# A change to a kernel

A Trainium2 kernel in Tile. Each change is traced through the code before it is run; then its result is given, and at the end why.

## The inputs

From the reference program:

~~~python
D_MODEL = 1024
BATCH = 1
SEQ = 512
DEPTH = 1
A_HEADS = 8
A_KV_HEADS = 2
A_HEAD_DIM = 64
WINDOW = 128
BLOCK = 128
B_HEADS = 8
B_NOPE_DIM = 64
B_ROPE_DIM = 32
B_V_DIM = 64
B_Q_RANK = 768
B_KV_RANK = 256
ROPE_THETA = 10000.0
N_GROUPS = 4
EXPERTS_PER_GROUP = 8
N_EXPERTS = N_GROUPS * EXPERTS_PER_GROUP
EXPERT_FF = 256
TOP_K_IN_GROUP = 2
LN_EPS = 1e-5
RMS_EPS = 1e-6
DEEPNORM_ALPHA = (2 * DEPTH) ** 0.25
DEEPNORM_BETA = (8 * DEPTH) ** -0.25
A_Q_COLS = A_HEADS * A_HEAD_DIM
A_KV_COLS = A_KV_HEADS * A_HEAD_DIM
A_WIDTH = A_HEADS * A_HEAD_DIM
B_WIDTH = B_HEADS * B_V_DIM
MIX_WIDTH = A_WIDTH + B_WIDTH
IN_SPLITS = (A_Q_COLS,
             A_Q_COLS + A_KV_COLS,
             A_Q_COLS + 2 * A_KV_COLS,
             A_Q_COLS + 2 * A_KV_COLS + B_Q_RANK,
             A_Q_COLS + 2 * A_KV_COLS + B_Q_RANK + B_KV_RANK)
IN_COLS = A_Q_COLS + 2 * A_KV_COLS + B_Q_RANK + B_KV_RANK + B_ROPE_DIM
NEG_BIG = -1e30
_drawn_inputs = setup_inputs
def setup_inputs(seed: int = 0) -> dict:
    key = jax.random.key(seed)
    ks = jax.random.split(key, 26)
    L, D = DEPTH, D_MODEL
    f32 = jnp.float32
    def nrm(k, shape, scale):
        return jax.random.normal(k, shape, f32) * scale
    offs = jax.random.randint(ks[1], (BATCH, 1), 0, 4096, dtype=jnp.int32)
    positions = jnp.arange(SEQ, dtype=jnp.int32)[None, :] + offs
    return {
        "x": nrm(ks[0], (BATCH, SEQ, D), 1.0),
        "positions": positions,
        "ln_emb_g": 1.0 + nrm(ks[2], (D,), 0.02),
        "ln_emb_b": nrm(ks[3], (D,), 0.02),
        "w_in": nrm(ks[4], (L, D, IN_COLS), D ** -0.5),
        "a_sink": nrm(ks[5], (L, A_HEADS), 1.0),
        "q_a_norm_g": 1.0 + nrm(ks[6], (L, B_Q_RANK), 0.02),
        "w_q_b": nrm(ks[7], (L, B_Q_RANK, B_HEADS * (B_NOPE_DIM + B_ROPE_DIM)), B_Q_RANK ** -0.5),
        "kv_a_norm_g": 1.0 + nrm(ks[8], (L, B_KV_RANK), 0.02),
        "w_kv_b": nrm(ks[9], (L, B_KV_RANK, B_HEADS * (B_NOPE_DIM + B_V_DIM)), B_KV_RANK ** -0.5),
        "out_norm_a_g": 1.0 + nrm(ks[10], (L, A_WIDTH), 0.02),
        "out_norm_b_g": 1.0 + nrm(ks[11], (L, B_WIDTH), 0.02),
        "w_out": nrm(ks[12], (L, MIX_WIDTH, D), MIX_WIDTH ** -0.5 * DEEPNORM_BETA),
        "ln_attn_g": 1.0 + nrm(ks[13], (L, D), 0.02),
        "ln_attn_b": nrm(ks[14], (L, D), 0.02),
        "w_group": nrm(ks[15], (L, D, N_GROUPS), D ** -0.5),
        "b_group": nrm(ks[16], (L, N_GROUPS), 0.01),
        "w_expert": nrm(ks[17], (L, D, N_EXPERTS), D ** -0.5),
        "b_expert": nrm(ks[18], (L, N_EXPERTS), 0.01),
        "w_gate": nrm(ks[19], (L, N_EXPERTS, D, EXPERT_FF), D ** -0.5),
        "w_up": nrm(ks[20], (L, N_EXPERTS, D, EXPERT_FF), D ** -0.5),
        "w_down": nrm(ks[21], (L, N_EXPERTS, EXPERT_FF, D), EXPERT_FF ** -0.5 * DEEPNORM_BETA),
        "ln_ffn_g": 1.0 + nrm(ks[22], (L, D), 0.02),
        "ln_ffn_b": nrm(ks[23], (L, D), 0.02),
    }
def setup_inputs(seed=0):
    import zlib
    import numpy as np
    out = dict(_drawn_inputs(seed))
    spreads = {}
    factors = {'a_sink': 8.0,
     'q_a_norm_g': 5.322,
     'kv_a_norm_g': 4.053,
     'out_norm_a_g': 42.89,
     'out_norm_b_g': 45.474,
     'b_group': 27.894,
     'b_expert': 8.0,
     'ln_ffn_g': 22.529,
     'ln_ffn_b': 23.212}
    for name, (base, spread) in spreads.items():
        noise = np.random.default_rng([zlib.crc32(name.encode()), seed]).standard_normal(out[name].shape)
        drawn = base * np.exp(spread * noise) if base else spread * noise
        out[name] = __import__('jax').numpy.asarray(drawn.astype(out[name].dtype))
    for name, factor in factors.items():
        out[name] = (out[name] * factor).astype(out[name].dtype)
    return out
~~~

## The kernel

This version passes the check below. Parts that the changes do not touch are left out, as marked.

~~~python
from collections import deque
from contextlib import ExitStack
import numpy as np
import concourse.bass as bass
import concourse.bacc as bacc
import concourse.tile as tile
from concourse.bass import ds
from concourse import mybir
from concourse.bass_utils import run_bass_kernel_spmd
F32 = mybir.dt.float32
F32R = mybir.dt.float32r
BF16 = mybir.dt.bfloat16
I32 = mybir.dt.int32
AF = mybir.ActivationFunctionType
ALU = mybir.AluOpType
AX = mybir.AxisListType
P = 128
S = 512
D = 1024
NT = S // P
NK = D // P
H = 8
NE = 32
FF = 256
CAP = 64
NCOMB = 2
LN_EPS = 1e-5
RMS_EPS = 1e-6
ALPHA = 2.0 ** 0.25
BIG = 1e30
C_ID = 0
C_IOTA = C_ID + 128
C_TOK = C_IOTA + CAP
C_DESC = C_TOK + NT
C_CAPS = C_DESC + NE
C_KEEP = C_CAPS + 7
C_MASK = C_KEEP
C_TRI = C_MASK + 384
C_INVA = C_TRI + 128
C_INVB = C_INVA + 32
C_N = C_INVB + 16
# ... lines 42 to 57 left out
def f32v(ap):
    return ap.bitcast(F32)
def build(tc, A, out, dbg=None):
    nc = tc.nc
    V, SC, PO, PE, SY = nc.vector, nc.scalar, nc.gpsimd, nc.tensor, nc.sync
    top = ExitStack()
    def pool(stack, name, bufs=1, side="left", space=None):
        if space is None:
            return stack.enter_context(tc.tile_pool(name=name, bufs=bufs, side=side, reuse_waits="tile"))
        return stack.enter_context(tc.tile_pool(name=name, bufs=bufs, space=space, reuse_waits="tile"))
    def dump(name, ap):
        if dbg is not None and name in dbg:
            SY.dma_start(out=dbg[name], in_=ap)
    yd = nc.dram_tensor("moe_rows", (2 * S, D), F32, kind="Internal").ap()
    side = deque()
    def tick(width=1):
        for g in list(side)[:width]:
            try:
                next(g)
            except StopIteration:
                side.remove(g)
    with top:
# ... lines 80 to 82 left out
        z = [hp.tile([P, D], F32, name=f"z{t}") for t in range(NT)]
        Mb = [hp.tile([P, NE], BF16, name=f"Mb{t}") for t in range(NT)]
        cnti = hp.tile([P, NE // 2 + 1], I32, name="cnti")
        cmb = [hp.tile([P, NE, 3], F32R, name=f"cmb{t}") for t in range(NT)]
        posm = [hp.tile([P, NE], F32, name=f"posm{t}") for t in range(NT)]
        m1 = pool(top, "m1")
        qall = m1.tile([P, NT, H, P], F32R, name="qall", tag="gu2")
        kall = m1.tile([P, 2, 2, S], F32R, name="kall", tag="dn2")
        vas = ExitStack()
        vap = pool(vas, "va")
        va0 = vap.tile([P, NT, P], F32, name="va0")
# ... lines 94 to 100 left out
        cst = cp.tile([P, C_KEEP], F32, name="cst")
        xs = []
        def load_x(t):
            x_ = lp.tile([P, D], F32, name="xt", bufs=3)
            for i in range(2):
                SY.dma_start(out=x_[:, 512 * i:512 * i + 512], in_=A["x"][0, t * P:(t + 1) * P, 512 * i:512 * i + 512])
            xs.append(x_)
        def bvec(pl, src, n, name):
            t = pl.tile([P, n], F32, name=name)
            SY.dma_start(out=t, in_=src.partition_broadcast(P))
            return t
# ... lines 112 to 114 left out
        SY.dma_start(out=cst, in_=A["cst"][:, :C_KEEP])
        def chunk_load(pieces):
            n = sum(w for _, w in pieces)
            hs = []
            for kk in range(2):
                wf = wp.tile([P, 4, 512], F32, name="wf", bufs=2)
# ... lines 121 to 126 left out
                wh = wp.tile([P, 4, 512], F32R, name="wh", bufs=2)
                wl = wp.tile([P, 4, 512], F32R, name="wl", bufs=2)
# ... lines 129 to 136 left out
        mhalf = cp.tile([P, 4], F32, name="mhalf")
        V.memset(mhalf, -0.5)
        def rsqrt(dst, src, mul, eps, post=None):
            n = dst.shape[-1]
            t = small.tile([P, n], F32, name="rsq_t")
            V.tensor_scalar(t, src, mul, eps, ALU.mult, ALU.add)
            if post is None:
                PO.tensor_tensor(dst, t, mhalf[:, :n], ALU.pow)
            else:
                t2 = small.tile([P, n], F32, name="rsq_t2")
                PO.tensor_tensor(t2, t, mhalf[:, :n], ALU.pow)
                V.tensor_scalar(dst, t2, post, None, ALU.mult)
        def ln_stats(src):
            st = small.tile([P, 2, 6], F32, name="ln_st")
            for i in range(2):
                V.bn_stats(st[:, i, :], src[:, 512 * i:512 * i + 512])
            mv = small.tile([P, 2], F32, name="ln_mv")
            V.bn_aggr(mv, st.rearrange("p a b -> p (a b)"))
            rs = small.tile([P, 1], F32, name="ln_rs")
            rsqrt(rs, mv[:, 1:2], 1.0, LN_EPS)
            return mv, rs
        def layer_norm(src, dst, g, b, tmp, parts=1):
            mv, rs = ln_stats(src)
            w = D // parts
            for i in range(parts):
                sl = slice(w * i, w * i + w)
                V.scalar_tensor_tensor(tmp[:, sl], src[:, sl], mv[:, 0:1], g[:, sl], ALU.subtract, ALU.mult)
                V.scalar_tensor_tensor(dst[:, sl], tmp[:, sl], rs, b[:, sl], ALU.mult, ALU.add)
        def split(src, hi, lo, ev=None):
            SC.copy(hi, src)
            (ev or V).tensor_tensor(lo, src, f32v(hi), ALU.subtract)
        def mm3(ps, ah, al, bh, bl, first, last):
            PE.matmul(ps, ah, bh, start=first, stop=False)
            PE.matmul(ps, ah, bl, start=False, stop=False)
            PE.matmul(ps, al, bh, start=False, stop=last)
        t1s = ExitStack()
        ps = pool(t1s, "ps", bufs=1, space=bass.MemoryType.PSUM)
        def pmm():
            return ps.tile([P, 512], F32, name="pmm", bufs=2)
        def pwo():
            return ps.tile([P, 512], F32, name="pwo", bufs=2)
        def ptr(dt=F32):
            return ps.tile([P, 512], dt, name="ptr", bufs=2)
        def pac():
            return ps.tile([P, 512], F32, name="pac", bufs=1)
        sidet = [["psd"], 0]
        def psd():
            sidet[1] += 1
            tag = sidet[0][sidet[1] % len(sidet[0])]
            return ps.tile([P, 512], F32, name="psd", tag=tag, bufs=2 if tag in ("ptr", "pmm") else 1)
        flip = [0]
        def pproj():
            flip[0] += 1
            return pwo() if flip[0] % 2 else pmm()
        hth = hpl.tile([P, NK, S], F32R, name="hth")
        htl = hpl.tile([P, NK, S], F32R, name="htl")
        chunks = []
        for t in range(NT):
# ... lines 195 to 198 left out
            tmp = lp.tile([P, D], F32, name="lnt")
# ... lines 200 to 213 left out
        cst2 = tp.tile([P, C_N - C_INVA], F32, name="cst2")
        SY.dma_start(out=cst2, in_=A["cst"][:, C_INVA:])
        posi = tp.tile([P, NT], I32, name="posi")
        SY.dma_start(out=posi, in_=A["positions"][0].rearrange("(t p) -> p t", p=P))
        posf = tp.tile([P, NT], F32, name="posf")
        V.tensor_copy(posf, posi)
        NF = 48
        ang = tp.tile([P, NT, NF], F32, name="ang")
# ... lines 222 to 224 left out
        kf = tp.tile([P, NT, NF], F32, name="kf")
        MAGIC = 12582912.0
# ... lines 227 to 235 left out
        hpi = tp.tile([P, 1], F32, name="hpi")
        V.memset(hpi, float(np.pi / 2))
        sn = tp.tile([P, NT, NF], F32, name="sn")
        cs = tp.tile([P, NT, NF], F32, name="cs")
        SC.activation(sn, ang, AF.Sin)
        V.scalar_tensor_tensor(ang, ang, -1.0, ang, ALU.mult, ALU.max)
        SC.activation(cs, ang, AF.Sin, bias=hpi, scale=-1.0)
        def rope_tab(o, n, mul, nm):
            ct = cqp.tile([P, NT, 2, n], F32, name=f"ct{nm}")
            st = cqp.tile([P, NT, 2, n], F32, name=f"st{nm}")
            for j in range(2):
                V.tensor_scalar(ct[:, :, j, :], cs[:, :, o:o + n], mul, None, ALU.mult)
                V.tensor_scalar(st[:, :, j, :], sn[:, :, o:o + n], mul if j else -mul, None, ALU.mult)
            return ct, st
# ... lines 250 to 252 left out
        def rope(dst, src, tab, t, nh, n, scr, scale=None):
            ct, st = tab
            w = 2 * n
            t1 = scr.tile([P, nh, w], F32, name="rp1")
            t2 = scr.tile([P, nh, w], F32, name="rp2")
# ... lines 258 to 273 left out
        rbias = cp.tile([P, 36], F32, name="rbias")
        SY.dma_start(out=rbias[:, 0:4], in_=A["b_group"][0].partition_broadcast(P))
        SY.dma_start(out=rbias[:, 4:36], in_=A["b_expert"][0].partition_broadcast(P))
        gq = cp.tile([P, 6], F32, name="gq")
        gkv = cp.tile([P, 2], F32, name="gkv")
        goa = cp.tile([P, 4], F32, name="goa")
        gob = cp.tile([P, 4], F32, name="gob")
        SY.dma_start(out=gq, in_=A["q_a_norm_g"][0].rearrange("(k p) -> p k", p=P))
        SY.dma_start(out=gkv, in_=A["kv_a_norm_g"][0].rearrange("(k p) -> p k", p=P))
        SY.dma_start(out=gob, in_=A["out_norm_b_g"][0].rearrange("(k p) -> p k", p=P))
        SY.dma_start(out=goa, in_=A["out_norm_a_g"][0].rearrange("(k p) -> p k", p=P))
        identr = cqp.tile([P, P], F32R, name="identr")
        V.tensor_copy(identr, ident)
        zr = tp.tile([P, D], F32, name="zr")
# ... lines 288 to 291 left out
        cth = cqp.tile([P, 8, S], F32R, name="cth")
        ctl = cqp.tile([P, 8, S], F32R, name="ctl")
        ssq = [cqp.tile([P, 4], F32, name=f"ssq{t}") for t in range(NT)]
        rq = [cqp.tile([P, 2], F32, name=f"rq{t}") for t in range(NT)]
        krr = [cqp.tile([P, 32], F32, name=f"krr{t}") for t in range(NT)]
# ... lines 297 to 299 left out
        def chunk(ch):
            n, hs = ch
            for t in range(NT):
                pp = pproj()
                for k in range(NK):
                    wh, wl = hs[k // 4]
                    mm3(pp[:, :n], hth[:, k, t * P:(t + 1) * P], htl[:, k, t * P:(t + 1) * P],
                        wh[:, k % 4, :n], wl[:, k % 4, :n], k == 0, k == NK - 1)
                yield t, pp
        def low_rank(t, pp, kk):
            cq_ = scr.tile([P, 512], F32, name="cqt")
            SC.copy(cq_, pp)
            pt = ptr()
            for k in range(4):
                PE.transpose(pt[:, k * P:(k + 1) * P], cq_[:, k * P:(k + 1) * P], ident)
            o = (slice(None), slice(4 * kk, 4 * kk + 4), slice(t * P, (t + 1) * P))
            split(pt.rearrange("p (a b) -> p a b", a=4), cth[o], ctl[o])
        for t, pp in chunk(chunks[0]):
            jk = scr.tile([P, 512], BF16, name="junk")
            SC.activation(jk, pp, AF.Square, accum_out=ssq[t][:, 0:1])
            low_rank(t, pp, 0)
        for t, pp in chunk(chunk_load([(1280, 512)])):
            for j in range(2):
                jk = scr.tile([P, 512], BF16, name="junk")
# ... lines 324 to 329 left out
        for t, pp in chunk(chunk_load([(1792, 32), (512, 256)])):
            rope(krr[t].unsqueeze(1), pp[:, 0:32].unsqueeze(1), tabb, t, 1, 16, scr)
            kr_ = scr.tile([P, 2, 64], F32, name="kar")
            rope(kr_, pp[:, 32:160].rearrange("p (a b) -> p a b", a=2), tabk, t, 2, 32, scr)
            SC.copy(va0[:, t], pp[:, 160:288])
            k2 = scr.tile([P, 2, 2, 2, 64], F32R, name="ka2")
# ... lines 336 to 346 left out
        for t, pp in chunk(chunk_load([(0, 512)])):
            qr_ = scr.tile([P, H, 64], F32, name="qar")
            rope(qr_, pp.rearrange("p (a b) -> p a b", a=H), tabq, t, H, 32, scr)
            q2 = scr.tile([P, H, 2, 64], F32R, name="qa2")
# ... lines 351 to 361 left out
        kth = bp.tile([96, H, S], F32R, name="kth")
        ktl = bp.tile([96, H, S], F32R, name="ktl")
        qth = bp.tile([96, H, S], F32R, name="qth")
        qtl = bp.tile([96, H, S], F32R, name="qtl")
        vb = [bp.tile([P, H, 64], F32, name=f"vb{t}") for t in range(NT)]
# ... lines 367 to 369 left out
        def wprep(dram, g, nk, c0, n):
            hi = w2.tile([P, 6, 384], F32R, name="w2h", bufs=1)
            lo = w2.tile([P, 6, 384], F32R, name="w2l", bufs=1)
            hi, lo = [x_.rearrange("p a b -> p (a b)")[:, :nk * n]
                      .rearrange("p (a b) -> p a b", a=nk) for x_ in (hi, lo)]
            for k in range(nk):
                wf = w2.tile([P, 512], F32, name="wf2", bufs=3)
                SY.dma_start(out=wf[:, :n], in_=dram[k * P:(k + 1) * P, c0:c0 + n])
                SC.activation(hi[:, k, :], wf[:, :n], AF.Copy, scale=g[:, k:k + 1])
                V.scalar_tensor_tensor(lo[:, k, :], wf[:, :n], g[:, k:k + 1], f32v(hi[:, k, :]),
                                       ALU.mult, ALU.subtract)
            return hi, lo
        def heads(src, hi, lo, c, t):
            pt = ptr()
            for i in range(4):
                PE.transpose(pt[:96, i * P:(i + 1) * P], src[:, i, :], ident)
            o = (slice(None), slice(4 * c, 4 * c + 4), slice(t * P, (t + 1) * P))
            split(pt[:96].rearrange("p (a b) -> p a b", a=4), hi[o], lo[o])
        for c in range(2):
            wh, wl = wprep(A["w_kv_b"][0], gkv, 2, 512 * c, 512)
            for t in range(NT):
                ts_ = slice(t * P, (t + 1) * P)
                kt_ = scr.tile([P, 4, 96], F32, name="ktok")
# ... lines 393 to 402 left out
        for c in range(2):
            wh, wl = wprep(A["w_q_b"][0], gq, 6, 384 * c, 384)
            for t in range(NT):
                ts_ = slice(t * P, (t + 1) * P)
                qt_ = scr.tile([P, 4, 96], F32, name="qtok")
# ... lines 408 to 418 left out
        woh = m2.tile([P, 4, D], F32R, name="wobh", tag="h2h")
        wol = m2.tile([P, 4, D], F32R, name="wobl", tag="gu0")
# ... lines 421 to 423 left out
        va = scr.tile([P, NT, P], F32, name="va", bufs=1)
        PO.tensor_copy(va, va0)
        mask = scr.tile([P, 384], F32, name="mask", bufs=1)
        SY.dma_start(out=mask, in_=A["cst"][:, C_MASK:C_MASK + 384])
        def wout(hi, lo, r0, g, pl, tags):
            for k in range(4):
                wf = pl.tile([P, D], F32, name="wfo", tag=tags[k % 2], bufs=1)
                SY.dma_start(out=wf, in_=A["w_out"][0, r0 + k * P:r0 + (k + 1) * P, :])
                SC.activation(hi[:, k, :], wf, AF.Copy, scale=g[:, k:k + 1])
                V.scalar_tensor_tensor(lo[:, k, :], wf, g[:, k:k + 1], f32v(hi[:, k, :]), ALU.mult, ALU.subtract)
            return hi, lo
        def finish(t, po, wo):
            woh, wol = wo
            oh = scr.tile([P, 4, P], F32R, name="aoh", bufs=2)
            ol = scr.tile([P, 4, P], F32R, name="aol", bufs=2)
            split(po.rearrange("p (a b) -> p a b", a=4), oh, ol)
            sq = scr.tile([P, 4, P], F32, name="asq", bufs=1)
            SC.activation(sq.rearrange("p a b -> p (a b)"), po, AF.Square)
            s1 = scr.tile([P, P], F32, name="asum", bufs=1)
            V.tensor_reduce(s1, sq.rearrange("p a b -> p b a"), AX.X, ALU.add)
            yield
            for c in range(2):
                pp = pwo()
                for k in range(4):
                    mm3(pp, oh[:, k, :], ol[:, k, :], woh[:, k, 512 * c:512 * c + 512],
                        wol[:, k, 512 * c:512 * c + 512], k == 0, k == 3)
                    if k == 1:
                        if c == 0:
                            sp = psd()
                            PE.matmul(sp[:, 0:1], s1, iota1[:, 0:1], start=True, stop=True)
                            rr = small.tile([P, 1], F32, name="rr")
                            rsqrt(rr, sp[:, 0:1], 1.0 / 512, RMS_EPS)
                        yield
                zc = z[t][:, 512 * c:512 * c + 512]
                V.scalar_tensor_tensor(zc, pp, rr, zc, ALU.mult, ALU.add)
                yield
        def normed(pr, den, n, eng):
            rc = small.tile([P, 1], F32, name="rc")
            V.reciprocal(rc, den)
            eng.tensor_scalar(pr[:, :n], pr[:, :n], rc, None, ALU.mult)
            return pr
        def scores_b(t, h):
            sp = pmm()
            ts_ = slice(t * P, (t + 1) * P)
            mm3(sp, qth[:, h, ts_], qtl[:, h, ts_], kth[:, h, :], ktl[:, h, :], True, True)
            nm = small.tile([P, 1], F32, name="bnm")
            V.tensor_reduce(nm, sp, AX.X, ALU.max, negate=True)
            pr = scr.tile([P, S + 1], F32, name="pr", bufs=3)
            den = small.tile([P, 1], F32, name="den")
            SC.activation(pr[:, :S], sp, AF.Exp, bias=nm, accum_out=den)
            return normed(pr, den, S, V if h % 2 else PO)
        def scores_a(t, h):
            k0, k1 = max(0, t - 1), min(NT, t + 2)
            nk = (k1 - k0) * P
            mo = P if t == 0 else 0
            g = h // 4
            sp = pmm()
            PE.matmul(sp[:, :nk], qa[t][:, h, :], kah[:, g, k0 * P:k1 * P], start=True, stop=False)
            PE.matmul(sp[:, :nk], qa[t][:, h, :], kal[:, g, k0 * P:k1 * P], start=False, stop=True)
            sm = scr.tile([P, 385], F32, name="sm", bufs=2)
            nm = small.tile([P, 1], F32, name="anm")
            V.tensor_tensor_reduce(sm[:, :nk], sp[:, :nk], mask[:, mo:mo + nk], 1.0,
                                   nsink[:, h:h + 1], ALU.add, ALU.min, nm)
            PO.tensor_copy(sm[:, nk:nk + 1], nsink[:, h:h + 1])
            pr = scr.tile([P, S + 1], F32, name="pr", bufs=3)
            den = small.tile([P, 1], F32, name="den")
            SC.activation(pr[:, :nk + 1], sm[:, :nk + 1], AF.Exp, bias=nm, scale=-1.0, accum_out=den)
            return normed(pr, den, nk, V)
        def probs_t(pr, n, ev):
            pt = ptr()
            for k in range(n):
                PE.transpose(pt[:, k * P:(k + 1) * P], pr[:, k * P:(k + 1) * P], ident)
            pT = scr.tile([P, S], F32, name="pT", bufs=4)
            ev(pT[:, :n * P], pt[:, :n * P])
            return pT
        def attend(units, done, hook=lambda i: None, width=1, evs=(SC.copy, V.tensor_copy)):
            prs, pts = {}, {}
            n = len(units)
            for i in range(n + 3):
# ... lines 503 to 505 left out
                if 2 <= i < n + 2:
                    pts[i - 2] = probs_t(prs.pop(i - 2), units[i - 2][5], evs[i % 2])
                if i >= 4 and i % 2 == 0:
                    (t, h0, _, vfn, k0, nk), h1 = units[i - 4], units[i - 3][1]
                    if h0 == 0:
                        po = pac()
                    pp = pts.pop(i - 4), pts.pop(i - 3)
                    for k in range(nk):
                        for j, h in enumerate((h0, h1)):
                            PE.matmul(po[64 * j:64 * j + 64, h0 // 2 * P:h0 // 2 * P + P], vfn(k0 + k, h),
                                      pp[j][:, k * P:(k + 1) * P], start=(k == 0), stop=(k == nk - 1))
                    if h1 == H - 1:
# ... lines 518 to 520 left out
        wob = wout(woh, wol, 512, gob, bp, ("wf0", "wf1"))
        attend([(t, h, scores_b, lambda k, h: vb[k][:, h, :], 0, NT) for t in range(NT) for h in range(H)],
               lambda t, po: side.append(finish(t, po, wob)))
        bst.close()
        vas.close()
        m4 = pool(top, "m4")
        pieces = {0: (m2, m3), 1: (m4, m4), 2: (m1, m1)}
        def load_pair(e0, slots, last=False):
            ws = []
            for i in range(2):
                pg, pd = pieces[slots[i]]
                gu = pg.tile([P, 2, 8, FF], F32, name=f"w_gu{slots[i]}", tag=f"gu{slots[i]}")
                dn = pd.tile([P, 2, D], F32, name=f"w_dn{slots[i]}", tag=f"dn{slots[i]}")
                ws.append((gu, dn))
            def src(w, i):
                w = w[0, ds(e0 + i, 1)] if not isinstance(e0, int) else w[0, e0 + i:e0 + i + 1]
                return w.rearrange("o (p k) f -> p (o k) f", p=P)
            def load_gu(i):
                for k, nm in enumerate(("w_gate", "w_up")):
                    SY.dma_start(out=ws[i][0][:, k], in_=src(A[nm], i))
            def load_dn(parts):
                w = D // parts
                for n in range(parts):
                    sl = slice(w * n, w * n + w)
                    for i in range(2):
                        SY.dma_start(out=ws[i][1][:, :, sl], in_=src(A["w_down"], i)[:, :, sl])
            load_gu(1)
            if last:
                return ws, lambda: (load_gu(0), load_dn(2))
            load_dn(1)
            load_gu(0)
            return ws
        als = ExitStack()
        wop = pool(als, "woa")
        rp_ = pool(als, "route")
        woah = wop.tile([P, 4, D], F32R, name="woah")
        woal = wop.tile([P, 4, D], F32R, name="woal")
        woa = wout(woah, woal, 0, goa, rp_, ("lng2", "lnb2"))
        lg2 = bvec(rp_, A["ln_attn_g"][0], D, "lng2")
        lb2 = bvec(rp_, A["ln_attn_b"][0], D, "lnb2")
        wr = rp_.tile([P, NK, 36], F32, name="wr")
        SY.dma_start(out=wr[:, :, 0:4], in_=A["w_group"][0].rearrange("(k p) g -> p k g", p=P))
        SY.dma_start(out=wr[:, :, 4:36], in_=A["w_expert"][0].rearrange("(k p) g -> p k g", p=P))
        trif = rp_.tile([P, P], F32, name="trif")
        SY.dma_start(out=trif, in_=A["cst"][:, C_TRI:C_TRI + P])
        tri = rp_.tile([P, P], BF16, name="tri")
        V.tensor_copy(tri, trif)
        onesb = rp_.tile([P, P], BF16, name="onesb")
        V.memset(onesb, 1.0)
        def rt_(n, nm):
            return rp_.tile([P, n], F32, name=nm, bufs=2)
        def first(vals, n, mx, nm):
            c_ = rt_(n, f"fc{n}")
            V.scalar_tensor_tensor(c_, vals, mx, desc[:, NE - n:], ALU.is_equal, ALU.mult)
            m_ = rt_(1, f"fm{n}")
            V.tensor_reduce(m_, c_, AX.X, ALU.max)
            o_ = rt_(n, nm)
            V.tensor_scalar(o_, c_, m_, None, ALU.is_equal)
            return o_
        h2 = {}
        wait = 3
        def finish_a(t, po):
            yield from finish(t, po, woa)
            if t == 0:
                h2["h"] = m2.tile([P, NT, D], F32R, name="h2hi", tag="h2h")
            last = t == NT - 1
            dump(f"za{t}", z[t])
            mv, rs = ln_stats(z[t])
            zt = rp_.tile([P, D], F32, name="zt", bufs=2)
            nb = small.tile([P, 1], F32, name="ln_nb")
            V.scalar_tensor_tensor(nb, mv[:, 0:1], -1.0, rs, ALU.mult, ALU.mult)
            for i in range(2):
                sl = slice(512 * i, 512 * i + 512)
                SC.activation(zt[:, sl], z[t][:, sl], AF.Identity, scale=rs, bias=nb)
                V.tensor_tensor(zt[:, sl], zt[:, sl], lg2[:, sl], ALU.mult)
                (V if last else PO).tensor_tensor(zt[:, sl], zt[:, sl], lb2[:, sl], ALU.add)
            dump(f"h2{t}", zt)
            for _ in range(wait):
                yield
            hT = rp_.tile([P, NK, P], F32, name="h2T", bufs=1)
            for kk in range(2):
                pt = psd()
                for k in range(4):
                    PE.transpose(pt[:, k * P:(k + 1) * P], zt[:, (4 * kk + k) * P:(4 * kk + k + 1) * P], ident)
                (V.tensor_copy if last and kk else SC.copy)(hT[:, 4 * kk:4 * kk + 4, :],
                                                            pt.rearrange("p (a b) -> p a b", a=4))
            hh = h2["h"][:, t]
            SC.copy(hh, zt)
            h2l[t] = hp.tile([P, D], F32R, name=f"h2l{t}", tag=f"z{t}")
            (V if last else PO).tensor_tensor(h2l[t], zt, f32v(hh), ALU.subtract)
            yield
            pl = psd()
            for k in range(NK):
                PE.matmul(pl[:, 0:36], hT[:, k, :], wr[:, k, :], start=(k == 0), stop=(k == NK - 1))
            lgt = rp_.tile([P, 36], F32, name="lgt", bufs=2)
            V.tensor_tensor(lgt, pl[:, 0:36], rbias, ALU.add)
            yield
            gl, el = lgt[:, 0:4], lgt[:, 4:36]
            gn = rt_(1, "gn")
            V.tensor_reduce(gn, gl, AX.X, ALU.max, negate=True)
            gm = rt_(1, "gm")
            V.tensor_reduce(gm, gl, AX.X, ALU.max)
            ge = rt_(4, "ge")
            gs_ = rt_(1, "gs")
            SC.activation(ge, gl, AF.Exp, bias=gn, accum_out=gs_)
            G = first(gl, 4, gm, "G")
            V.tensor_scalar(G, G, 1.0, BIG, ALU.subtract, ALU.mult)
            em = rt_(NE, "em")
            V.tensor_tensor(em.rearrange("p (a b) -> p a b", a=4), el.rearrange("p (a b) -> p a b", a=4),
                            G.unsqueeze(2).to_broadcast([P, 4, 8]), ALU.add)
            mm = rt_(2, "mm")
            V.tensor_reduce(mm[:, 0:1], em, AX.X, ALU.max)
            M1 = first(em, NE, mm[:, 0:1], "M1")
            V.scalar_tensor_tensor(em, M1, -3e38, em, ALU.mult, ALU.add)
            V.tensor_reduce(mm[:, 1:2], em, AX.X, ALU.max)
            M2 = first(em, NE, mm[:, 1:2], "M2")
            V.tensor_tensor(Mb[t], M1, M2, ALU.add)
            yield
            pc = psd()
            for u in range(t):
                PE.matmul(pc[:, 0:NE], onesb, Mb[u], start=(u == 0), stop=False)
            PE.matmul(pc[:, 0:NE], tri, Mb[t], start=(t == 0), stop=True)
            V.scalar_tensor_tensor(posm[t], pc[:, 0:NE], 1.0, Mb[t], ALU.add, ALU.mult)
            yield
            e2 = rt_(1, "e2")
            V.tensor_tensor(e2, mm[:, 1:2], mm[:, 0:1], ALU.subtract)
            SC.activation(e2, e2, AF.Exp)
            dn = rt_(1, "dn")
            V.scalar_tensor_tensor(dn, e2, 1.0, gs_, ALU.add, ALU.mult)
            w2 = rt_(2, "w2")
            V.reciprocal(w2[:, 0:1], dn)
            V.tensor_tensor(w2[:, 1:2], w2[:, 0:1], e2, ALU.mult)
            V.scalar_tensor_tensor(cmb[t][:, :, 0], M2, 512.0, toks[:, t:t + 1].to_broadcast([P, NE]),
                                   ALU.mult, ALU.add)
            wc = rt_(NE, "wc")
            V.tensor_scalar(wc, M1, w2[:, 0:1], None, ALU.mult)
            V.scalar_tensor_tensor(wc, M2, w2[:, 1:2], wc, ALU.mult, ALU.add)
            V.tensor_copy(cmb[t][:, :, 1], wc)
            V.tensor_tensor(cmb[t][:, :, 2], wc, f32v(cmb[t])[:, :, 1], ALU.subtract)
            if last:
                pn = psd()
                for u in range(NT):
                    PE.matmul(pn[:, 0:NE], onesb, Mb[u], start=(u == 0), stop=(u == NT - 1))
                pm_ = rt_(NE // 2, "pm")
                V.tensor_reduce(pm_, pn[:, 0:NE].rearrange("p (a b) -> p a b", b=2), AX.X, ALU.max)
                ge_ = rp_.tile([P, NE // 2, 7], F32, name="pge", bufs=1)
                V.tensor_tensor(ge_, pm_.unsqueeze(2).to_broadcast([P, NE // 2, 7]),
                                caps.unsqueeze(1).to_broadcast([P, NE // 2, 7]), ALU.is_gt)
                cf = rt_(NE // 2 + 1, "cf")
                V.tensor_reduce(cf[:, 0:NE // 2], ge_, AX.X, ALU.add)
                V.tensor_reduce(cf[:, NE // 2:], cf[:, 0:NE // 2], AX.X, ALU.max)
                V.tensor_copy(cnti, cf)
        h2l = {}
        units = []
        for t in range(NT):
            k0, k1 = max(0, t - 1), min(NT, t + 2)
            units += [(t, h, scores_a, lambda k, h: va[:, k, 64 * (h // 4):64 * (h // 4) + 64], k0, k1 - k0)
                      for h in range(H)]
        def hook(i):
            if i == 12:
                h2["w0"] = load_pair(0, (0, 1))
# ... lines 682 to 688 left out
        ps = pool(top, "ps2", space=bass.MemoryType.PSUM)
        wk = pool(top, "work2", bufs=2, side="right")
        m5 = pool(top, "m5", side="right")
        m6 = pool(top, "m6")
        pieces.update({3: (m6, m6), 4: (m6, m6), 5: (m5, m5)})
        RING = 6
        def select(pos):
            sel = []
            for t in range(NT):
                n = pos[t].shape[-1]
                sl = wk.tile([P, 4, CAP], F32R, name="sel", bufs=8)
                V.tensor_tensor(sl[:, :n], pos[t].unsqueeze(2).to_broadcast([P, n, CAP]),
                                iota1.unsqueeze(1).to_broadcast([P, n, CAP]), ALU.is_equal)
                sel.append(sl.rearrange("p a b -> p (a b)")[:, :n * CAP])
            return sel
        def gather(sel):
            xT = []
            n = sel[0].shape[-1]
            for j2 in range(4):
                x_ = wk.tile([P, 2, 4 * CAP], F32, name="xT", bufs=8)
                pg = ps.tile([P, 2, 4 * CAP], F32, name="p_g", bufs=2)
                for jj in range(2):
                    j = 2 * j2 + jj
                    for t in range(NT):
                        PE.matmul(pg[:, jj, :n], h2["h"][:, t, j::8], sel[t], start=(t == 0), stop=False)
                        PE.matmul(pg[:, jj, :n], h2l[t][:, j::8], sel[t], start=False, stop=(t == NT - 1))
                (SC.copy if j2 % 2 else V.tensor_copy)(x_[:, :, :n], pg[:, :, :n])
                xT.append(x_)
            return xT
        def places(sel, cm):
            pi = ps.tile([P, 16], F32, name="p_i", bufs=1)
            for t in range(NT):
                PE.matmul(pi[:, 0:6], sel[t], cm[t].rearrange("p a b -> p (a b)"), start=(t == 0), stop=(t == NT - 1))
            pis = wk.tile([P, 6], F32, name="pis", bufs=2)
            V.tensor_copy(pis, pi[:, 0:6])
            row = wk.tile([P, 1], F32, name="row", bufs=3)
            wsl = wk.tile([P, 1], F32, name="wsl", bufs=3)
            for i in range(2):
                hs = slice(64 * i, 64 * i + 64)
                V.tensor_copy(row[hs], pis[hs, 3 * i:3 * i + 1])
                V.tensor_tensor(wsl[hs], pis[hs, 3 * i + 1:3 * i + 2], pis[hs, 3 * i + 2:3 * i + 3], ALU.add)
            return row, wsl
        def rows(row):
            idx = wk.tile([P, 1], I32, name="idx", bufs=6)
            tt = wk.tile([P, 1], F32, name="idt", bufs=3)
            V.tensor_scalar(tt, row, 0.0, 4096.0, ALU.is_equal, ALU.mult)
            V.scalar_tensor_tensor(idx, row, -1.0, tt, ALU.add, ALU.add)
            return idx
        def hidden(xT, ws, q=0, meanwhile=lambda: None):
            pg = ps.tile([P, 2, FF], F32, name="p_gu", bufs=2)
            for j in range(8):
                for i in range(2):
                    PE.matmul(pg[64 * i:64 * i + 64], xT[j // 2][:, j % 2, 64 * (2 * q + i):64 * (2 * q + i) + 64],
                              ws[i][0][:, :, j, :], start=(j == 0), stop=(j == 7))
            hid = wk.tile([P, FF], F32, name="hid", bufs=1)
            SC.activation(hid, pg[:, 0, :], AF.Silu)
            V.tensor_tensor(hid, hid, pg[:, 1, :], ALU.mult)
            meanwhile()
            pt = ps.tile([P, 2, P], F32, name="p_t", bufs=1)
            for j in range(2):
                PE.transpose(pt[:, j, :], hid[:, j::2], ident)
            hT = wk.tile([P, 2, P], F32, name="hidT", bufs=1)
            V.tensor_copy(hT, pt)
            return hT
        def down(hT, ws, put):
            for n in range(2):
                py = ps.tile([P, 512], F32, name="p_y", bufs=2)
                for j in range(2):
                    for i in range(2):
                        PE.matmul(py[64 * i:64 * i + 64, :], hT[:, j, 64 * i:64 * i + 64],
                                  ws[i][1][:, j, 512 * n:512 * n + 512], start=(j == 0), stop=(j == 1))
                put(slice(512 * n, 512 * n + 512), py)
        def scatter(hT, ws, place, slot):
            y = pieces[slot][0].tile([P, D], F32, name="y", tag=f"gu{slot}")
            row, wsl = place
            idx = rows(row)
            def put(sl, py):
                if sl.start:
                    SC.mul(y[:, sl], py, wsl)
                else:
                    V.tensor_scalar(y[:, sl], py, wsl, None, ALU.mult)
            down(hT, ws, put)
            PO.indirect_dma_start(out=yd, out_offset=bass.IndirectOffsetOnAxis(ap=idx[:, :1], axis=0),
                                  in_=y, in_offset=None, bounds_check=2 * S - 1, oob_is_err=False)
        def slots(p):
            return (2 * p) % RING, (2 * p + 1) % RING
        NP = NE // 2
        ND = NP - NCOMB
        ws = {0: h2["w0"]}
        for p in (1, 2):
            ws[p] = load_pair(2 * p, slots(p))
        def two_pairs(p):
            sel = select([posm[t][:, 2 * p:2 * p + 4] for t in range(NT)])
            return sel, gather(sel)
        nxt = two_pairs(0)
        for p in range(ND):
            q = p % 2
            if q == 0:
                sel, xT = nxt
            pl = places([s_[:, P * q:P * q + P] for s_ in sel], [cmb[t][:, 2 * p:2 * p + 2] for t in range(NT)])
            scatter(hidden(xT, ws[p], q), ws[p], pl, slots(p)[0])
            if p + 3 < NP - 1:
                ws[p + 3] = load_pair(2 * p + 6, slots(p + 3))
            if q == 0:
                nxt = two_pairs(p + 2)
            if p == ND - 2:
                ws[NP - 1], load_rest = load_pair(NE - 2, slots(NP - 1), True)
        free = slots(ND - 1)
        nmax = nc.values_load(cnti[0:1, NP:NP + 1], min_val=0, max_val=S // CAP)
        with tc.If(nmax > 0):
            with tc.For_i(0, NP) as p_:
                more = nc.values_load(cnti[0:1, ds(p_, 1)], min_val=0, max_val=S // CAP)
                off = wk.tile([P, 1], F32, name="off", bufs=1)
                V.memset(off, 0.0)
                with tc.For_i(0, more) as r_:
                    V.tensor_scalar(off, off, float(CAP), None, ALU.add)
                    pos2, cmb2 = [], []
                    for t in range(NT):
                        a_ = wk.tile([P, 2], F32, name=f"pos2{t}", bufs=1)
                        V.tensor_copy(a_, posm[t][:, ds(p_ * 2, 2)])
                        V.tensor_scalar(a_, a_, off, None, ALU.subtract)
                        b_ = wk.tile([P, 2, 3], F32R, name=f"cmb2{t}", bufs=1)
                        V.tensor_copy(b_, f32v(cmb[t])[:, ds(p_ * 2, 2)])
                        pos2.append(a_)
                        cmb2.append(b_)
                    sel2 = select(pos2)
                    xT2 = gather(sel2)
                    w_ = load_pair(p_ * 2, free)
                    scatter(hidden(xT2, w_), w_, places(sel2, cmb2), free[0])
        def ring(slot, part, shape, dt, nm):
            pl = pieces[slot][0 if part == "gu" else 1]
            return pl.tile(shape, dt, name=nm, tag=f"{part}{slot}")
        top.enter_context(tc.manual_schedule(engines={V.engine, SC.engine, SY.engine, PE.engine, PO.engine}))
        s0, s1 = free
        rows1 = ring(s1, "gu", [P, NT, D], F32, "rows1")
        rows0 = ring(s0, "gu", [P, NT, D], F32, "rows0")
        gb = ring(s0, "dn", [P, 2, D], F32, "gb3")
        tl = ring(s1, "dn", [P, 2 * D], F32R, "tl")
        for t in range(NT):
            for k, r in enumerate((rows0, rows1)):
                SY.dma_start(out=r[:, t], in_=yd[S * k + t * P:S * k + (t + 1) * P, :])
        for i, nm in enumerate(("ln_ffn_g", "ln_ffn_b")):
            SY.dma_start(out=gb[:, i], in_=A[nm][0].partition_broadcast(P))
        load_rest()
        idr = tl[:, S * NCOMB:S * NCOMB + P]
        V.tensor_copy(idr, ident)
        def last_places(p, sel):
            se = [s_[:, P * (p % 2):P * (p % 2) + P] for s_ in sel]
            wsl = places(se, [cmb[t][:, 2 * p:2 * p + 2] for t in range(NT)])[1]
            pt = ps.tile([P, S], F32R, name="p_t", bufs=1)
            for t in range(NT):
                PE.transpose(pt[:, t * P:(t + 1) * P], se[t], idr)
            sT = tl[:, S * (p - ND):S * (p - ND) + S]
            SC.copy(sT, f32v(pt))
            return sT, wsl
        def weighted(p, place, hT, y2):
            wsl = place[1]
            def put(sl, py):
                n = sl.start // 512
                SC.activation(y2[0][n], py, AF.Copy, scale=wsl)
                V.scalar_tensor_tensor(y2[1][n], py, wsl, f32v(y2[0][n]), ALU.mult, ALU.subtract)
            down(hT, ws[p], put)
            return place[0], y2
        def halves(t):
            return [[t[:, k, 512 * n:512 * n + 512] for n in range(2)] for k in range(2)]
        def total(t):
            PO.tensor_tensor(rows0[:, t], rows0[:, t], rows1[:, t], ALU.add)
            for hl in (h2["h"][:, t], h2l[t]):
                V.scalar_tensor_tensor(rows0[:, t], f32v(hl), ALPHA, rows0[:, t], ALU.mult, ALU.add)
        parts = []
        sel, xT = nxt
        pls = [last_places(ND, sel), last_places(ND + 1, sel)]
        hT = hidden(xT, ws[ND], 0)
        y2 = ring(slots(ND)[0], "gu", [P, 2, D], F32R, "y2")
        parts.append(weighted(ND, pls[0], hT, halves(y2)))
        for t in range(NT):
            total(t)
        ah = ring(s1, "gu", [P, NT, D], F32R, "acch")
        al = ring(slots(ND)[1], "gu", [P, NT, D], F32R, "accl")
        for t in range(NT):
            split(rows0[:, t], ah[:, t], al[:, t], PO if t % 2 else V)
        pzs = {}
        def pz_first(t):
            tags = (("p_g", 2), ("p_g", 2)), (("p_gu", 2), ("p_gu", 2)), (("p_t", 1), ("p_i", 1)), (("p_y", 2), ("p_y", 2))
            pzs[t] = [ps.tile([P, 512], F32, name="pz", tag=tg, bufs=b) for tg, b in tags[t]]
            for n, pz in enumerate(pzs[t]):
                sl = slice(512 * n, 512 * n + 512)
                PE.matmul(pz, idr, ah[:, t, sl], start=True, stop=False)
                PE.matmul(pz, idr, al[:, t, sl], start=False, stop=False)
                for i in range(NCOMB - 1):
                    pz_part(t, n, i, False)
        def pz_part(t, n, i, last):
            sT, y2 = parts[i]
            for k in range(2):
                PE.matmul(pzs[t][n], sT[:, t * P:(t + 1) * P], y2[k][n], start=False, stop=last and k == 1)
        pz_first(0)
        hT = hidden(xT, ws[ND + 1], 1)
        pz_first(1)
        pz_first(2)
        y2 = ring(slots(ND + 1)[0], "gu", [P, 2, D], F32R, "y2")
        parts.append(weighted(ND + 1, pls[1], hT, halves(y2)))
        pz_first(NT - 1)
        o = ring(s0, "gu", [P, NT, D], F32, "o")
        pend = deque()
        for t in range(NT):
            sm = small.tile([P, 2], F32, name="ln_sum")
            for n in range(2):
                pz_part(t, n, NCOMB - 1, True)
                SC.activation(o[:, t, 512 * n:512 * n + 512], pzs[t][n], AF.Copy, accum_out=sm[:, n:n + 1])
            nm = small.tile([P, 1], F32, name="ln_nm")
            V.tensor_scalar(nm, sm[:, 0:1], sm[:, 1:2], -1.0 / D, ALU.add, ALU.mult)
            jk = wk.tile([P, D], BF16, name="jk", tag="xT", bufs=8)
            sq = small.tile([P, 1], F32, name="ln_sq")
            SC.activation(jk, o[:, t], AF.Square, bias=nm, accum_out=sq)
            if pend:
                pend.popleft()()
            V.scalar_tensor_tensor(o[:, t], o[:, t], nm, gb[:, 0], ALU.add, ALU.mult)
            def end(t=t, sq=sq):
                rs = small.tile([P, 1], F32, name="ln_rs")
                rsqrt(rs, sq, 1.0 / D, LN_EPS)
                for n in range(2):
                    sl = slice(512 * n, 512 * n + 512)
                    V.scalar_tensor_tensor(o[:, t, sl], o[:, t, sl], rs, gb[:, 1, sl], ALU.mult, ALU.add)
                    SY.dma_start(out=out[0, t * P:(t + 1) * P, sl], in_=o[:, t, sl])
            pend.append(end)
        while pend:
            pend.popleft()()
_INS = ["x", "positions", "ln_emb_g", "ln_emb_b", "w_in", "a_sink", "q_a_norm_g", "w_q_b", "kv_a_norm_g", "w_kv_b",
        "out_norm_a_g", "out_norm_b_g", "w_out", "ln_attn_g", "ln_attn_b", "w_group", "b_group", "w_expert",
        "b_expert", "w_gate", "w_up", "w_down", "ln_ffn_g", "ln_ffn_b"]
def kernel(**inputs):
    nc = bacc.Bacc("TRN2", target_bir_lowering=False, num_devices=1)
    arrays, aps = {}, {}
    for name in _INS:
        a = np.ascontiguousarray(inputs[name])
        arrays[f"in_{name}"] = a
        aps[name] = nc.dram_tensor(f"in_{name}", a.shape, mybir.dt.from_np(a.dtype), kind="ExternalInput").ap()
    c = shape_constants()
    arrays["cst"] = c
    aps["cst"] = nc.dram_tensor("cst", c.shape, F32, kind="ExternalInput").ap()
    out = nc.dram_tensor("out", (1, S, D), F32, kind="ExternalOutput").ap()
    with tile.TileContext(nc, schedule_with_timeline_sim=True) as tc:
        build(tc, aps, out)
    r = run_bass_kernel_spmd(nc, [arrays], core_ids=[0])
    return r.results[0]["out"]
~~~

## The check

Each version is built for the chip and then run in the instruction-level simulator with its race detector on. The run must end, and the outputs must be finite and agree with the reference within bounds. A version can fail by a data race, a semaphore race, a deadlock, NaN or inf, wrong values, a read of memory that it has not written, or a refusal by the build. The simulator fills memory that was never written with NaN and refuses most reads of bytes that still belong to an earlier tile. Tile gives a tile its slot at its first write; tiles of one tag take their slots in the order in which the code first writes them, while other ready work may be reordered; a deadlock over slots is found when the kernel is built.

## Change 1, to the kernel above

~~~diff
--- before.py
+++ after.py
@@ -538,16 +538,14 @@
             def load_gu(i):
                 for k, nm in enumerate(("w_gate", "w_up")):
                     SY.dma_start(out=ws[i][0][:, k], in_=src(A[nm], i))
-            def load_dn(parts):
-                w = D // parts
-                for n in range(parts):
-                    sl = slice(w * n, w * n + w)
-                    for i in range(2):
-                        SY.dma_start(out=ws[i][1][:, :, sl], in_=src(A["w_down"], i)[:, :, sl])
+            def load_dn(c0, w):
+                for i in range(2):
+                    SY.dma_start(out=ws[i][1][:, :, c0:c0 + w], in_=src(A["w_down"], i)[:, :, c0:c0 + w])
             load_gu(1)
             if last:
-                return ws, lambda: (load_gu(0), load_dn(2))
-            load_dn(1)
+                load_dn(0, 512)
+                return ws, lambda: (load_gu(0), load_dn(512, 512))
+            load_dn(0, D)
             load_gu(0)
             return ws
         als = ExitStack()
@@ -827,9 +825,9 @@
         for t in range(NT):
             for k, r in enumerate((rows0, rows1)):
                 SY.dma_start(out=r[:, t], in_=yd[S * k + t * P:S * k + (t + 1) * P, :])
+        load_rest()
         for i, nm in enumerate(("ln_ffn_g", "ln_ffn_b")):
             SY.dma_start(out=gb[:, i], in_=A[nm][0].partition_broadcast(P))
-        load_rest()
         idr = tl[:, S * NCOMB:S * NCOMB + P]
         V.tensor_copy(idr, ident)
         def last_places(p, sel):
@@ -852,49 +850,60 @@
         def halves(t):
             return [[t[:, k, 512 * n:512 * n + 512] for n in range(2)] for k in range(2)]
         def total(t):
-            PO.tensor_tensor(rows0[:, t], rows0[:, t], rows1[:, t], ALU.add)
+            (V if t > 1 else PO).tensor_tensor(rows0[:, t], rows0[:, t], rows1[:, t], ALU.add)
             for hl in (h2["h"][:, t], h2l[t]):
                 V.scalar_tensor_tensor(rows0[:, t], f32v(hl), ALPHA, rows0[:, t], ALU.mult, ALU.add)
+            SC.copy(ah[t], rows0[:, t])
         parts = []
         sel, xT = nxt
         pls = [last_places(ND, sel), last_places(ND + 1, sel)]
         hT = hidden(xT, ws[ND], 0)
         y2 = ring(slots(ND)[0], "gu", [P, 2, D], F32R, "y2")
         parts.append(weighted(ND, pls[0], hT, halves(y2)))
+        ah_ = ring(slots(ND)[1], "gu", [P, NT, D], F32R, "acch")
+        ah = [ah_[:, t] for t in range(NT)]
         for t in range(NT):
             total(t)
-        ah = ring(s1, "gu", [P, NT, D], F32R, "acch")
-        al = ring(slots(ND)[1], "gu", [P, NT, D], F32R, "accl")
+        al_ = ring(s1, "gu", [P, NT, D], F32R, "accl")
+        al = [al_[:, t] for t in range(NT)]
         for t in range(NT):
-            split(rows0[:, t], ah[:, t], al[:, t], PO if t % 2 else V)
+            (V if t > 1 else PO).tensor_tensor(al[t], rows0[:, t], f32v(ah[t]), ALU.subtract)
         pzs = {}
-        def pz_first(t):
-            tags = (("p_g", 2), ("p_g", 2)), (("p_gu", 2), ("p_gu", 2)), (("p_t", 1), ("p_i", 1)), (("p_y", 2), ("p_y", 2))
-            pzs[t] = [ps.tile([P, 512], F32, name="pz", tag=tg, bufs=b) for tg, b in tags[t]]
-            for n, pz in enumerate(pzs[t]):
-                sl = slice(512 * n, 512 * n + 512)
-                PE.matmul(pz, idr, ah[:, t, sl], start=True, stop=False)
-                PE.matmul(pz, idr, al[:, t, sl], start=False, stop=False)
-                for i in range(NCOMB - 1):
-                    pz_part(t, n, i, False)
-        def pz_part(t, n, i, last):
+        tags = {(0, 0): "p_g", (0, 1): "p_g", (1, 0): "p_i", (1, 1): "p_gu", (2, 0): "p_gu", (2, 1): "p_t",
+                (3, 0): "p_y", (3, 1): "p_y"}
+        def pz_part(t, n, i, last=False):
+            if (t, n) not in pzs:
+                tg = tags[t, n]
+                pzs[t, n] = ps.tile([P, 512], F32, name="pz", tag=tg, bufs=1 if tg in ("p_i", "p_t") else 2)
             sT, y2 = parts[i]
             for k in range(2):
-                PE.matmul(pzs[t][n], sT[:, t * P:(t + 1) * P], y2[k][n], start=False, stop=last and k == 1)
-        pz_first(0)
-        hT = hidden(xT, ws[ND + 1], 1)
-        pz_first(1)
-        pz_first(2)
+                PE.matmul(pzs[t, n], sT[:, t * P:(t + 1) * P], y2[k][n], start=(i == 0 and k == 0), stop=last and k == 1)
+        def pz_acc(t, n):
+            for a_ in (ah, al):
+                PE.matmul(pzs[t, n], idr, a_[t][:, 512 * n:512 * n + 512], start=False, stop=False)
+        early = ((0, 0), (0, 1), (1, 0))
+        for tn in early:
+            pz_part(*tn, 0)
+        def meanwhile():
+            for tn in early:
+                pz_acc(*tn)
+            pz_part(1, 1, 0)
+            pz_acc(1, 1)
+        hT = hidden(xT, ws[ND + 1], 1, meanwhile)
         y2 = ring(slots(ND + 1)[0], "gu", [P, 2, D], F32R, "y2")
+        pz_part(2, 0, 0)
+        pz_acc(2, 0)
         parts.append(weighted(ND + 1, pls[1], hT, halves(y2)))
-        pz_first(NT - 1)
+        for tn in ((2, 1), (3, 0), (3, 1)):
+            pz_part(*tn, 0)
+            pz_acc(*tn)
         o = ring(s0, "gu", [P, NT, D], F32, "o")
         pend = deque()
         for t in range(NT):
             sm = small.tile([P, 2], F32, name="ln_sum")
             for n in range(2):
                 pz_part(t, n, NCOMB - 1, True)
-                SC.activation(o[:, t, 512 * n:512 * n + 512], pzs[t][n], AF.Copy, accum_out=sm[:, n:n + 1])
+                SC.activation(o[:, t, 512 * n:512 * n + 512], pzs[t, n], AF.Copy, accum_out=sm[:, n:n + 1])
             nm = small.tile([P, 1], F32, name="ln_nm")
             V.tensor_scalar(nm, sm[:, 0:1], sm[:, 1:2], -1.0 / D, ALU.add, ALU.mult)
             jk = wk.tile([P, D], BF16, name="jk", tag="xT", bufs=8)
~~~

### Trace

1. The diff, hunk by hunk.
   - `load_dn(c0, w)` takes a column range. With `last`, half 0 of `w_down` is loaded at the call and half 1 in the returned lambda (tags dn0, dn1).
   - `load_rest()` moves ahead of the two `gb` DMAs on SY.
   - `total` does its add on V for t = 2, 3 and adds `SC.copy(ah[t], rows0[:, t])`.
   - `acch` moves from gu3 to gu5, and `accl` from gu5 to gu3. The difference runs on PO for t = 0, 1 and on V for t = 2, 3.
   - `pz` tiles are keyed `(t, n)` with a new tag map, and `start=True` moves to the y2 matmul. `pz_acc` is added, and part of the work goes into `hidden` through `meanwhile`.
   - The final copy reads `pzs[t, n]`.

2. Ring numbers. NP = 16, ND = 14, RING = 6. `slots(12)` = (0, 1), `slots(13)` = (2, 3) = free, `slots(14)` = (4, 5), `slots(15)` = (0, 1). So s0 = 2 and s1 = 3.

3. Does the early half of `w_down` overwrite something live? The call is at p == 12, after `scatter(hidden(xT, ws[p], q), ws[p], ...)` for pair 12. That `down` is the last reader of pair 12's dn0 and dn1. Pair 13 reads dn2 and dn3, and the overflow loop loads into `free` = (2, 3). `gb3` and `tl` take dn2 and dn3. Nothing else printed takes tag dn0 or dn1, so the new tiles stay in place across the `If`, as gu1 of the same pair does. The SY DMA waits for PE's `down` of pair 12, which depends on no later load.

4. Are all dn bytes written before reading? `load_dn(0, 512)` covers columns 0 to 511 for i = 0, 1, and the lambda's `load_dn(512, 512)` covers 512 to 1023. `down` reads `512 * n:512 * n + 512` for n = 0, 1 in `weighted(ND + 1, ...)`, long after `load_rest()`. For ordinary pairs, `load_dn(0, D)` is the slice 0:1024 that `parts=1` gave, dynamic `e0` included. Covered.

5. Can `load_rest()` before `gb` form a cycle on SY? Its `load_gu(0)` first writes gu0, whose previous tile is `y` of pair 12. That tile is freed by an indirect DMA issued before the `If`. The second dn half waits for no reader, since nobody has read that tile yet. The `gb` DMAs then wait for dn2's old readers, all earlier. The rows DMAs still stand in front of both. No edge points backwards.

6. Name binding in `total`: it reads `ah`, and `ah = [ah_[:, t] for t in range(NT)]` stands before the loop that calls `total(t)`. `al` is bound before its loop. `pz_acc` reads both later. `tags` in `wout` is a parameter, so the new dictionary does not shadow it.

7. Does `acch` in gu5 destroy weights still needed? gu5 holds `w_gu5` of pair 14, read by `hidden(xT, ws[ND], 0)`. That call precedes. The `down` for pair 14 reads only `ws[i][1]`, tag dn. The SC copy waits for those PE reads and then proceeds. Both tags hold 4·1024·4 = 16384 bytes, equal to 2·8·256·4, so no slot grows.

8. `accl` in gu3, behind `rows1`: the readers of `rows1` are four adds, PO for t = 0, 1 and V for t = 2, 3. The first write of `accl` is PO's t = 0 difference, after PO's two adds in its queue. It must wait for V's adds 2 and 3. V's preceding work is the `scalar_tensor_tensor` pairs for t = 0, 1, which need only PO's two adds, already ahead, and, before add 3, the pair for t = 2, which needs V's own add 2. V's own differences come later. PO → V → PO is forward in time, so it closes without a loop.

9. Values of hi and lo. For t = 0: add, two ALPHA terms, then `SC.copy(ah[0], rows0[:, 0])`, then `rows0 - f32v(ah[0])`. Nothing modifies `rows0[:, 0]` afterwards. Likewise for t = 3. `rows0` (gu2) is followed by `o`, whose first write is in the last loop, after every difference. PO's operands are all SBUF, and the F32R outputs are of the kind `split` wrote before.

10. PSUM capacity of `ps2`: p_g 2, p_i 1, p_gu 2, p_t 1, p_y 2 = 8 banks. A `pz` of 512 fp32 is one bank. The map uses p_g twice, p_i once, p_gu twice, p_t once, p_y twice: eight tiles with the same `bufs`. No growth, but each must find its slot free while holding it to the end.

11. Early three. p_g slots: the last `p_g` tiles were copied into `xT`, before this section. p_i: `last_places(15)` is its last `places`, freed by `V.tensor_copy(pis, ...)`. Nobody asks for p_g or p_i again. Closed.

12. p_gu: `hidden(14)` took one slot, call it X; `hidden(15)` takes Y. Inside `meanwhile`, (1, 1) takes X, freed by pair 14's Silu and multiply. (2, 0) comes after `hidden` returns and takes Y, whose readers (Silu, multiply) were issued before `meanwhile()`. Would a p_gu tile be wanted later? No further `hidden` follows.

13. p_t: is it wanted by `hidden(15)` while a pz holds it? Map (2, 1) → p_t is first written after `weighted(ND + 1, ...)`. `hidden(15)` transposes into p_t first, and `V.tensor_copy(hT, pt)` frees it. p_y: both `down` tiles of pair 15 are allocated and read in `put` before (3, 0) and (3, 1) are written. Had (3, n) come earlier, PE would have stuck; the order `parts.append(...)` then `for tn in ((2, 1), (3, 0), (3, 1))` closes it.

14. Queue cycle through `meanwhile`? PE: gate/up matmuls of pair 15, then `pz_acc(0, 0)` waiting for `al[0]` on PO, then the transposes. V: differences 2 and 3, then the `hid` multiply, which waits only for PE's gate/up and Silu. SC: y2 activations, four `ah` copies, Silu. `al[0..3]` depend on V, PO and SC work ahead of the `hid` operations. No engine ahead needs the transposes. `hid` and `hidT`, bufs=1, are freed by pair 14's transposes and `down`, earlier on PE.

15. Accumulation. The first touch of (0, 0) is `pz_part(..., 0)`: k = 0 `start=True`, k = 1 False, then `pz_acc` twice False, then `i` = 1: both False, `stop` at k = 1. The same holds for the other seven. Each tile owns its bank, so by the Trainium skill's PSUM page a `first_mm` in another bank clears none of its bits. `pz_acc` always follows `pz_part` of the same key. The sum is ah + al + pair 14 hi/lo + pair 15 hi/lo, the same terms as before in another order.

16. Y2 buffers: the first y2 in gu4 stays until pz parts with i = 0 finish; the second is in gu0, first written in `weighted(15)` after `hidden(15)` read `w_gu0`. They are distinct tags, and `parts[0]` is still gu4 when (3, 1) reads it.

17. Last loop: `pzs[t, n]` exists for all eight keys, so `pz_part(..., True)` allocates nothing. `jk` on tag xT is unchanged.

18. Weighing: no fault was found. The riskiest new access is `accl`'s first write over `rows1`, with adds split between PO and V; it is closed by both adds standing before the difference loop, whose release waits for all readers. Next is the p_t and p_y reuse, closed by (2, 1), (3, 0) and (3, 1) following `weighted`. The omitted lines are not touched by these accesses. The forecast is a pass.

Verdict before the run: it passes the check (chance of passing: 90 in 100).

### Result

The version passed the check.

## Why change 1 passed

A near version deadlocked:

~~~text
DeadlockException: Deadlock detected!
Tile acch_5818 (needed by I-5823, InstTensorCopy from kernel.py::166) is waiting for a slot of tag 'gu3' of pool 'm6' (bufs=1); all of that tag's slots are held by rows1_5721.
If the tiles on a line above must be live at the same time, raise bufs= for their tag or give some of them another tag.
  line 936, in kernel: with tile.TileContext(nc, schedule_with_timeline_sim=True) as tc:
~~~

From that version to this one:

~~~diff
--- before.py
+++ after.py
@@ -854,5 +854,5 @@
             for hl in (h2["h"][:, t], h2l[t]):
                 V.scalar_tensor_tensor(rows0[:, t], f32v(hl), ALPHA, rows0[:, t], ALU.mult, ALU.add)
-            split(rows0[:, t], ah[t], al[t], V if t > 1 else PO)
+            SC.copy(ah[t], rows0[:, t])
         parts = []
         sel, xT = nxt
@@ -861,9 +861,12 @@
         y2 = ring(slots(ND)[0], "gu", [P, 2, D], F32R, "y2")
         parts.append(weighted(ND, pls[0], hT, halves(y2)))
-        ah_ = ring(s1, "gu", [P, NT, D], F32R, "acch")
-        al_ = ring(slots(ND)[1], "gu", [P, NT, D], F32R, "accl")
-        ah, al = [ah_[:, t] for t in range(NT)], [al_[:, t] for t in range(NT)]
+        ah_ = ring(slots(ND)[1], "gu", [P, NT, D], F32R, "acch")
+        ah = [ah_[:, t] for t in range(NT)]
         for t in range(NT):
             total(t)
+        al_ = ring(s1, "gu", [P, NT, D], F32R, "accl")
+        al = [al_[:, t] for t in range(NT)]
+        for t in range(NT):
+            (V if t > 1 else PO).tensor_tensor(al[t], rows0[:, t], f32v(ah[t]), ALU.subtract)
         pzs = {}
         tags = {(0, 0): "p_g", (0, 1): "p_g", (1, 0): "p_i", (1, 1): "p_gu", (2, 0): "p_gu", (2, 1): "p_t",
~~~

The riskiest place is the reuse of gu3, because `rows1` still holds it while `total` runs four adds. Here `acch` goes to gu5 by `ah_ = ring(slots(ND)[1], "gu", ...)`. Its old weights were last read by `hidden(xT, ws[ND], 0)`. `SC.copy(ah[t], rows0[:, t])` can therefore write before the later adds.

`accl` takes gu3, but its first write is in a second loop, after `for t in range(NT): total(t)`, so every reader of `rows1` stands ahead of it.

The near version put `acch` in gu3 and called `split` inside `total`. The copy for t = 0 then needed the slot while the adds for t = 1 to 3 had still to read `rows1`. The message names that pair: acch_5818, needed by the InstTensorCopy I-5823, waits for 'gu3', held by rows1_5721.

The likely cycle runs through PO: the t = 0 subtract waits for that copy, and the t = 1 add stands behind the subtract. The message does not print this part.

The rule, from the message and the code: with `bufs=1`, a tile's first write must not precede, in the fixed order, a reader of the slot's holder that it in turn holds back.

The trace in hindsight. The forecast was right. Step 8 decided it: four adds read `rows1`, PO's two stand ahead of the first `accl` write, and V's two depend only on earlier work. Step 7 closed the matching risk for `acch` in gu5.



Recounted: slots (0, 1), (2, 3), (4, 5), (0, 1) for pairs 12 to 15; 16384 bytes for the gate/up weight tile and for each of `acch` and `accl` (`y` and `y2` under gu tags are smaller); 8 PSUM banks; eight `pz` keys.

The pass settles, for the simulator, the slot orders of steps 5, 8 and 12 to 14, and the accumulation of step 15. No step rested on a left-out line. A run on a chip: not run.

To carry over. When a manually scheduled kernel moves a tile into a `bufs=1` slot, list every reader of the slot's holder, per engine, and check that none stands behind work that needs the new tile's first write. Splitting one loop into two, or moving one tile to another tag, can decide this.
